# A change to a kernel

A Trainium2 kernel in Tile. Each change is traced through the code before it is run; then its result is given, and at the end why.

## The inputs

From the reference program:

~~~python
D_MODEL = 1024
BATCH = 1
SEQ = 512
DEPTH = 2
GRID_W = 64
CTX_LEN = 256
N_Q_HEADS = 8
N_KV_HEADS = 2
GQA_GROUP = N_Q_HEADS // N_KV_HEADS
HEAD_DIM = 128
ATTN_WIDTH = N_Q_HEADS * HEAD_DIM
KV_WIDTH = N_KV_HEADS * HEAD_DIM
ROPE_THETA = 10000.0
ROPE_FREQS = HEAD_DIM // 4
Q_BLOCK = 128
ATTN_SCALE = 1.0 / math.sqrt(HEAD_DIM)
GMLP_WIDTH = D_MODEL
GMLP_GROUPS = 4
GMLP_GROUP_DIM = GMLP_WIDTH // GMLP_GROUPS
CHUNK = 128
CONV_WIDTH = D_MODEL
CONV_KERNEL = 31
CONV_PAD = CONV_KERNEL // 2
N_BRANCHES = 3
D_FF = 4 * D_MODEL
EPS = 1e-6
Q_OFF = 0
K_OFF = Q_OFF + ATTN_WIDTH
V_OFF = K_OFF + KV_WIDTH
GU_OFF = V_OFF + KV_WIDTH
GV_OFF = GU_OFF + GMLP_WIDTH
CG_OFF = GV_OFF + GMLP_WIDTH
GATE_OFF = CG_OFF + 2 * CONV_WIDTH
IN_COLS = GATE_OFF + N_BRANCHES * D_MODEL
DEPTH_2 = 1
HEAD_DIM_2 = 64
GDN_HEADS = 6
GDN_CONV = 4
GDN_CHUNK = 64
GDN_WIDTH = GDN_HEADS * HEAD_DIM_2
NSA_HEADS = 6
NSA_KV_HEADS = 2
NSA_GROUP = NSA_HEADS // NSA_KV_HEADS
CMP_LEN = 32
WINDOW = 512
def setup_inputs(seed=0):
    out = dict(first_inputs(seed))
    for name, value in second_inputs(seed + 1).items():
        if name != "x":
            out[name + "_2"] = value
    return out
def setup_inputs(seed=0):
    import zlib
    import numpy as np
    out = dict(_drawn_inputs(seed))
    spreads = {}
    factors = {'ctx': 4.208,
     'q_norm_g': 8.0,
     'k_norm_g': 8.0,
     'conv_b': 7.147,
     'conv_norm_b': 8.0,
     'norm_mix_2': 5.479,
     'gdn_norm_2': 8.0,
     'nsa_q_norm_2': 8.0,
     'nsa_k_norm_2': 8.0,
     'cmp_pos_2': 6.276,
     'norm_ffn_2': 4.411}
    for name, (base, spread) in spreads.items():
        noise = np.random.default_rng([zlib.crc32(name.encode()), seed]).standard_normal(out[name].shape)
        drawn = base * np.exp(spread * noise) if base else spread * noise
        out[name] = __import__('jax').numpy.asarray(drawn.astype(out[name].dtype))
    for name, factor in factors.items():
        out[name] = (out[name] * factor).astype(out[name].dtype)
    return out
~~~

## The kernel

This version passes the check below. Parts that the changes do not touch are left out, as marked.

~~~python
import math
from contextlib import ExitStack
import numpy as np
import concourse.bass as bass
import concourse.tile as tile
from concourse import mybir
F32 = mybir.dt.float32
F32R = mybir.dt.float32r
AF = mybir.ActivationFunctionType
ALU = mybir.AluOpType
AX = mybir.AxisListType.X
PSUM = bass.MemoryType.PSUM
DRAM = bass.MemoryType.DRAM
P = 128
D = 1024
KT = 8
S = 512
NCTX = 256
EPS = 1e-6
CW = 256
Q0, K0, V0, GU0, GV0, CG0, CG1, GA0, GG0, GC0 = (
    0, 1024, 1280, 1536, 2560, 3584, 4608, 5632, 6656, 7680)
PC_MIXPRE, PC_MIXPOST, PC_FFPRE, PC_FFPOST, PC_CB, PC_CNG, PC_CNB, PC_GN = range(0, 64, 8)
PC_QN, PC_KN, PC_CONV, PC_ADAB = 64, 65, 66, 314
PC_N = 362
# ... lines 26 to 30 left out
    def __init__(self, b, n, T, dt, name, new=None):
        self.b, self.n, self.T, self.dt, self.name = b, n, T, dt, name
        self.new = new or b.t
        self.per = S // T
        self.tiles = {}
    def k(self, i):
        t = i // self.per
        if t not in self.tiles:
            self.tiles[t] = self.new(f"{self.name}{t}", self.dt)
        o = (i % self.per) * self.T
        return self.tiles[t][:, o:o + self.T]
class Cols:
    def __init__(self, fm, c0, c1):
        self.fm, self.c0, self.c1, self.T = fm, c0, c1, c1 - c0
    def k(self, i):
        return self.fm.k(i)[:, self.c0:self.c1]
class Tiles:
    def __init__(self, tiles):
        self.tiles, self.T = tiles, S
    def k(self, i):
        return self.tiles[i]
HALVES = ((0, 256), (256, 512))
NB = {"n": 5, "e": 2, "wr": 4, "wh": 4, "wl": 4, "gl": 3, "sm": 32, "t": 51}
class Parts:
    def __init__(self, b, n, T, dt, name, new=None):
        self.T = T
        self.parts = [FM(b, n, 256, dt, f"{name}{i}", new) for i in range(T // 256)]
    def cut(self, c0, c1):
        return [(self.parts[a // 256], a, a + 256) for a in range(c0, c1, 256)]
class Stream:
    def __init__(self, name, T, ctx):
        self.name, self.T, self.nt, self.ctx = name, T, T // P, ctx
        self.halves = HALVES if T == S else ((0, T),)
def advance(g, n=1):
    for _ in range(n):
        if next(g, "end") == "end":
            return False
    return True
def interleave(a, b, na, nb):
    la = lb = True
    while la or lb:
        la = la and advance(a, na)
        lb = lb and advance(b, nb)
class Builder:
    def __init__(self, es, tc, I):
        self.tc, self.nc, self.I = tc, tc.nc, I
# ... lines 77 to 79 left out
        self.cp = ent(tc.tile_pool(name="cp", bufs=1))
        self.wp = ent(tc.tile_pool(name="wp", bufs=2))
        self.sp = ent(tc.tile_pool(name="sp", bufs=4))
        self.tp = ent(tc.tile_pool(name="tp", bufs=NB["t"]))
        self.dp = ent(tc.tile_pool(name="dp", bufs=1, space=DRAM))
# ... lines 85 to 88 left out
    def nm(self, name):
        self.uid += 1
        return f"{name}_{self.uid}"
    def fy(self, name, dt=F32):
        return self.xp.tile([P, S], dt, tag="fy", bufs=self.nfy, name=self.nm(name))
    def t(self, name, dt=F32):
        return self.tp.tile([P, S], dt, tag="t", name=self.nm(name))
    def n(self, name, T=S, dt=F32):
        return self.sp.tile([P, S], dt, tag="n", bufs=NB["n"], name=self.nm(name))[:, 0:T]
    def e(self, name, T=S, dt=F32):
        return self.sp.tile([P, S], dt, tag="e", bufs=NB["e"], name=self.nm(name))[:, 0:T]
    def psum(self, name="g"):
        return self.ps.tile([P, 512], F32, tag="g", bufs=4, name=self.nm(name))
    def psum2(self, name="s"):
        if self.ps_y:
            return self.ps.tile([P, 512], F32, tag="y", bufs=4, name=self.nm(name))
        return self.ps.tile([P, 1024], F32, tag="s2", bufs=2, name=self.nm(name))
    def small(self, n, name="sm"):
        return self.sp.tile([P, 24], F32, tag="sm", bufs=NB["sm"], name=self.nm(name))[:, 0:n]
    def tick(self, w=1.0):
        if self.in_bg:
            return
        self.bg_acc += self.bg_rate * w
        while self.bg and self.bg_acc >= 1.0:
            self.bg_acc -= 1.0
            self.run_bg()
    def run_bg(self):
        self.in_bg = True
        self.bg.pop(0)()
        self.in_bg = False
    def flush_bg(self):
        while self.bg:
            self.run_bg()
        self.bg_acc = 0.0
    def keeping(self, load, passes=2, num=KT):
        kept = {}
        def run(number):
            n = NB["wh"] if number < passes - 1 else 0
            ks = list(range(num))[::-1] if number % 2 else list(range(num))
            for i, k in enumerate(ks):
                W = kept.pop(k, None)
                if W is None:
                    W = load(k)
                if i >= num - n:
                    kept[k] = W
                yield k, W
                del W
        return run
    def wload(self, ap, n=KT * P):
        nc = self.nc
        raw = self.wp.tile([P, KT * P], F32, tag="wr", bufs=NB["wr"], name=self.nm("wr"))[:, 0:n]
        nc.sync.dma_start(raw, ap)
        hi = self.wp.tile([P, KT * P], F32R, tag="wh", bufs=NB["wh"], name=self.nm("wh"))[:, 0:n]
        lo = self.wp.tile([P, KT * P], F32R, tag="wl", bufs=NB["wl"], name=self.nm("wl"))[:, 0:n]
        nc.scalar.copy(hi, raw)
        self.wcount += 1
        eng = nc.gpsimd if self.pool_share and self.wcount % self.pool_share == 0 else nc.vector
        eng.tensor_tensor(lo, raw, hi.bitcast(F32), ALU.subtract)
        return hi, lo
    def wload_t(self, ap):
        nc, r = self.nc, []
        raw = self.wp.tile([P, KT * P], F32, tag="wr", bufs=NB["wr"], name=self.nm("wr"))
        nc.sync.dma_start(raw, ap)
        for u in range(2):
            hi, lo = self.t("wth", F32R), self.t("wtl", F32R)
            self.split(raw[:, u * S:(u + 1) * S], hi, lo)
            r += [[w[:, k * P:(k + 1) * P] for w in (hi, lo)] for k in range(4)]
        return r
    def mm3(self, ps, a, b, start, stop):
        mm = self.nc.tensor.matmul
        mm(ps, a[0], b[0], start=start, stop=False)
        mm(ps, a[0], b[1], start=False, stop=False)
        mm(ps, a[1], b[0], start=False, stop=stop)
    def gemm(self, ps, W, act, n=P, ks=range(KT), first=0, last=KT - 1):
        for k in ks:
            w = W[k] if len(W) == KT else [w[:, k * n:(k + 1) * n] for w in W]
            self.mm3(ps, w, [x.k(k) for x in act], k == first, k == last)
    def wload_tok(self, ap):
        r = []
        for u in range(2):
            W = self.wload(ap[u])
            r += [[w[:, k * CW:(k + 1) * CW] for w in W] for k in range(4)]
        return r
    def gemm_tok(self, ps, W, act, j):
        for k in range(KT):
            self.mm3(ps, [x.k(k)[:, j * P:(j + 1) * P] for x in act], W[k], k == 0, k == KT - 1)
    def split(self, src, hi, lo):
        self.nc.scalar.copy(hi, src)
        self.nc.vector.tensor_sub(lo, src, hi.bitcast(F32))
    def colsum(self, acc, T, ps=None):
        ps = self.psum2("cs") if ps is None else ps
        for j in range(T // P):
            self.nc.tensor.matmul(ps[:, j:j + 1], acc[:, j * P:(j + 1) * P], self.ones, start=True, stop=True)
        return ps[:, :T // P]
    def rsqrt(self, ss, n, scale, post=None, rows=P):
        nc = self.nc
        v = self.small(n)[0:rows]
        nc.vector.tensor_scalar(v, ss, scale, EPS, op0=ALU.mult, op1=ALU.add)
        r = self.small(n)[0:rows]
        nc.gpsimd.tensor_tensor(r, v, self.mhalf[0:rows].to_broadcast([rows, n]), ALU.pow)
        if post is not None:
            r2 = self.small(n)[0:rows]
            nc.vector.tensor_scalar(r2, r, post, None, op0=ALU.mult)
            return r2
        return r
    def bcast(self, col, T, ps=None):
        ps = self.psum2("bc") if ps is None else ps
        for j in range(T // P):
            self.nc.tensor.transpose(ps[:, j * P:(j + 1) * P],
                                     col[:, j:j + 1].to_broadcast([P, P]), self.ident)
        return ps[:, :T]
    def add_sq(self, acc, src, k, tile, eng=None):
        nc = self.nc
        if k == 0:
            nc.scalar.activation(acc, src, AF.Square)
        else:
            sq = tile("sq", acc.shape[1])
            nc.scalar.activation(sq, src, AF.Square)
            (eng or nc.gpsimd).tensor_tensor(acc, acc, sq, ALU.add)
    def row_scale(self, acc, T):
        return self.rsqrt(self.colsum(acc, T), T // P, 1.0 / D)
    def norm_apply(self, x, T, bc, A, B, hi, lo, ks=range(KT)):
        nc = self.nc
        for k in ks:
            u = self.n("u", T)
            nc.vector.tensor_mul(u, x.k(k), bc)
            f = self.n("f", T)
            if B is None:
                nc.scalar.activation(hi.k(k), u, AF.Copy, scale=A[:, k:k + 1])
                nc.gpsimd.tensor_scalar(f, u, A[:, k:k + 1], 1.0, op0=ALU.mult, op1=ALU.mult)
            else:
                nc.scalar.activation(hi.k(k), u, AF.Identity, scale=A[:, k:k + 1], bias=B[:, k:k + 1])
                nc.gpsimd.tensor_scalar(f, u, A[:, k:k + 1], B[:, k:k + 1], op0=ALU.mult, op1=ALU.add)
            nc.vector.tensor_tensor(lo.k(k), f, hi.k(k).bitcast(F32), ALU.subtract)
    def new_act(self, T, name, n=KT):
        return [FM(self, n, T, F32R, name + "h"), FM(self, n, T, F32R, name + "l")]
    def load_x(self, dram, T, name):
        x = FM(self, KT, T, F32, name)
        per = S // T
        for k in range(0, KT, per):
            x.k(k)
            self.nc.sync.dma_start(x.tiles[k // per], dram[:, k * T:(k + per) * T])
        return x
    def load_half(self, x, dram, i):
        T = dram.shape[1] // KT
        src = dram.rearrange("p (k t) -> p k t", t=T)
        for k in range(0, KT, 2):
            x.k(k)
            self.nc.sync.dma_start(x.tiles[k // 2].rearrange("p (k t) -> p k t", t=256),
                                   src[:, k:k + 2, i * 256:i * 256 + 256])
    def store_half(self, x, dram, i):
        T = dram.shape[1] // KT
        dst = dram.rearrange("p (k t) -> p k t", t=T)
        for k, t in x.tiles.items():
            self.nc.sync.dma_start(dst[:, 2 * k:2 * k + 2, i * 256:i * 256 + 256],
                                   t.rearrange("p (k t) -> p k t", t=256))
    def store_x(self, x, dram):
        for i, t in x.tiles.items():
            self.nc.sync.dma_start(dram[:, i * S:(i + 1) * S], t)
    def setup(self):
        nc, I = self.nc, self.I
        self.mhalf = self.cp.tile([P, 1], F32, name="mhalf")
        nc.vector.memset(self.mhalf, -0.5)
        self.ones = self.cp.tile([P, 1], F32, name="ones")
        nc.vector.memset(self.ones, 1.0)
        self.ident = self.cp.tile([P, P], F32, name="ident")
        nc.sync.dma_start(self.ident, I["ident"])
        self.c2 = self.cp.tile([P, 91], F32, name="c2")
        nc.sync.dma_start(self.c2, I["c2"])
        self.nm2 = self.c2[:, 75:91]
    def setup_layers(self, pool):
        nc, I = self.nc, self.I
        self.lp = pool
        self.cc = pool.tile([P, 2 * KT], F32, name="cc")
        nc.sync.dma_start(self.cc, I["cc"])
        sc = pool.tile([P, 2 * KT], F32, name="scc")
        nc.scalar.activation(sc, self.cc, AF.Silu)
        self.st = pool.tile([P, KT, 32], F32, name="adast")
        nc.vector.memset(self.st, 0.0)
        nc.vector.tensor_copy(self.st[:, :, 0:2], sc.rearrange("p (k v) -> p k v", v=2))
        self.pcol, self.mod, self.wsT, self.bsb = [], [], {}, {}
        for l in range(2):
            pc = pool.tile([P, PC_N], F32, name=f"pcol{l}")
            nc.sync.dma_start(pc, I["pcol"][l])
            self.pcol.append(pc)
            self.mod.append(pool.tile([P, 12, 2, 4], F32, name=f"mod{l}"))
    def setup_rope(self):
        nc, I, pool = self.nc, self.I, self.lp
        self.cos = pool.tile([P, S], F32, name="cos")
        self.sin = pool.tile([P, S], F32, name="sin")
        nc.sync.dma_start(self.cos, I["cos"])
        nc.sync.dma_start(self.sin, I["sin"])
    def setup_gmlp(self, l):
        nc, I, pool = self.nc, self.I, self.xp
        ws = pool.tile([P, 4, P], F32, tag="wsT", bufs=1, name=self.nm("wsT"))
        nc.sync.dma_start(ws, I["gmlp_wsT"][l])
        self.wsT[l] = ws
        bb = pool.tile([P, 4, P], F32, tag="bsb", bufs=1, name=self.nm("bsb"))
        nc.sync.dma_start(bb.rearrange("p a b -> p (a b)"),
                          I["gmlp_bs"][l].rearrange("a b -> (a b)").partition_broadcast(P))
        self.bsb[l] = bb
    def ada_jobs(self, l, c0, c1):
        nc = self.nc
        jobs = []
        v = {}
        def chunk(c, g):
            if g == 0:
                v[c] = self.psum("ada")[:, 0:CW]
            raw = self.wp.tile([P, KT * P], F32, tag="wr", bufs=NB["wr"], name=self.nm("wr"))
            nc.sync.dma_start(raw, self.I["ada_w"][l, c, g])
            for u in range(2):
                for h in range(2):
                    r = slice(64 * u + 32 * h, 64 * u + 32 * h + 32)
                    nc.tensor.matmul(v[c][r], self.st[:, 2 * g + u, :], raw[:, (2 * u + h) * CW:(2 * u + h + 1) * CW],
                                     start=(g == 0), stop=(g == 3))
        def row(c):
            r = self.lp.tile([P, CW], F32, tag="adarow", bufs=2, name=self.nm("adarow"))
            nc.vector.tensor_copy(r, v[c])
            v[c] = r
        def end(c):
            ps = self.psum("adat")[:, 0:CW]
            for b in range(2):
                nc.tensor.transpose(ps[:, b * P:(b + 1) * P], v[c][:, b * P:(b + 1) * P], self.ident)
            pv = ps.rearrange("p (b u h x) -> p h b u x", b=2, u=2, h=2)
            pc = self.pcol[l][:, PC_ADAB + 4 * c:PC_ADAB + 4 * c + 4]
            for x in range(2):
                dst = self.mod[l][:, c, x, :]
                for h in range(2):
                    nc.vector.tensor_reduce(dst[:, 2 * h:2 * h + 2], pv[:, h, :, :, x], AX, ALU.add)
                nc.vector.tensor_add(dst, dst, pc)
            del v[c]
        for c in range(c0, c1):
            for g in range(4):
                jobs.append(lambda c=c, g=g: chunk(c, g))
                if g == 1 and c > c0:
                    jobs.append(lambda c=c: end(c - 1))
            jobs.append(lambda c=c: row(c))
        return jobs + [lambda: None, lambda: end(c1 - 1)]
    def ada_slow_jobs(self, l):
        nc = self.nc
        v = {}
        def chunk(c, g):
            if g == 0:
                v[c] = [[self.acc(256, "adaacc") for _ in range(2)] for _ in range(2)]
            raw = self.wp.tile([P, KT * P], F32, tag="wr", bufs=NB["wr"], name=self.nm("wr"))
            nc.sync.dma_start(raw, self.I["ada_w"][l, c, g])
            for u in range(2):
                for s in range(2):
                    col = self.st[:, 2 * g + u, s:s + 1]
                    for a, w in zip(v[c][s], (raw[:, u * S:u * S + 256], raw[:, u * S + 256:u * S + S])):
                        if g == u == 0:
                            nc.vector.tensor_scalar(a, w, col, None, op0=ALU.mult)
                        else:
                            nc.vector.scalar_tensor_tensor(a, w, col, a, op0=ALU.mult, op1=ALU.add)
        def end(c):
            ps = self.psum("adat")
            for s in range(2):
                for b in range(4):
                    nc.tensor.matmul(ps[:, 4 * s + b:4 * s + b + 1], v[c][s][b // 2][:, b % 2 * P:b % 2 * P + P], self.ones,
                                     start=True, stop=True)
            for s in range(2):
                nc.vector.tensor_add(self.mod[l][:, c, s, :], ps[:, 4 * s:4 * s + 4],
                                     self.pcol[l][:, PC_ADAB + 4 * c:PC_ADAB + 4 * c + 4])
            del v[c]
        jobs = []
        for c in range(12):
            jobs += [lambda c=c, g=g: chunk(c, g) for g in range(4)] + [lambda c=c: end(c)]
        return jobs
    def vec(self, l, i, s):
        return self.mod[l][:, 2 * i:2 * i + 2, s, :]
    def fold(self, l, s, i, pc, plus_one, name):
        nc = self.nc
        r = self.lp.tile([P, KT], F32, tag=f"fold{s}_{i}", bufs=2, name=self.nm(name))
        g = self.pcol[l][:, pc:pc + KT].rearrange("p (a b) -> p a b", b=4)
        nc.vector.scalar_tensor_tensor(r.rearrange("p (a b) -> p a b", b=4), self.vec(l, i, s),
                                       1.0 if plus_one else 0.0, g, op0=ALU.add, op1=ALU.mult)
        return r
    def shift(self, l, s, i, name):
        r = self.lp.tile([P, KT], F32, tag=f"shift{s}_{i}", bufs=2, name=self.nm(name))
        self.nc.vector.tensor_copy(r.rearrange("p (a b) -> p a b", b=4), self.vec(l, i, s))
        return r
    def win(self, l, c0):
        return self.wload(self.I["w_in"][l, c0 // P, 0])
    def win_tok(self, l, c0):
        return self.wload_tok(self.I["w_in_t"][l, (c0 - GV0) // CW if c0 >= GV0 else 4])
    def rope(self, ps, T, t0, g):
        nc = self.nc
        a = self.n("ra", T)
        nc.scalar.activation(a, ps, AF.Copy, scale=g)
        r = self.n("rr", T)
        nc.scalar.activation(r[0:64], ps[64:128], AF.Copy, scale=g[64:128])
        nc.scalar.activation(r[64:128], ps[0:64], AF.Copy, scale=g[0:64])
        nc.vector.tensor_mul(a, a, self.cos[:, t0:t0 + T])
        nc.gpsimd.tensor_tensor(r, r, self.sin[:, t0:t0 + T], ALU.mult)
        nc.vector.tensor_add(a, a, r)
        return a
    def kv(self, st, l, h, c0, c1):
        nc, T = self.nc, c1 - c0
        hv = [Cols(x, c0, c1) for x in h]
        g = self.pcol[l][:, PC_KN:PC_KN + 1]
        K, V = self.new_act(T, "k" + st.name, 2), self.new_act(256, "v" + st.name, T // P)
        pend = []
        for m in range(2):
            ps = self.psum("k")[:, :T]
            self.gemm(ps, self.win(l, K0 + m * P), hv)
            sq = self.n("ksq", T)
            nc.scalar.activation(sq, ps, AF.Square)
            if st.ctx:
                a = self.n("ka", T)
                nc.scalar.activation(a, ps, AF.Copy, scale=g)
            else:
                a = self.rope(ps, T, c0, g)
            pend.append((a, sq))
            self.tick()
        W = self.win_tok(l, V0)
        for j in range(T // P):
            ps = self.psum("v")[:, :CW]
            self.gemm_tok(ps, W, hv, j)
            self.split(ps, V[0].k(j), V[1].k(j))
            if j == 0:
                ss = [self.colsum(sq, T) for _, sq in pend]
                rs = [self.rsqrt(x, T // P, 1.0 / P) for x in ss]
            self.tick()
        for m, (a, sq) in enumerate(pend):
            bc = self.bcast(rs[m], T)
            nc.vector.tensor_mul(a, a, bc)
            self.split(a, K[0].k(m), K[1].k(m))
        return K, V
    def attention(self, st, l, h, kvs, fill=()):
        nc, T, nqp = self.nc, st.T, st.nt // 2
        g = self.pcol[l][:, PC_QN:PC_QN + 1]
        O = FM(self, KT, T, F32, "o" + st.name)
        W = len(kvs) * 256
        nk = W // P
        vt = [[v.k(j) for v in V] for (K, V) in kvs for j in range(2)]
        qs, work = {}, {}
        def project(hd, part):
            if part == 0:
                qs[hd] = [self.psum("q")[:, :T], self.win(l, Q0 + hd * P)]
                self.gemm(*qs[hd], h, ks=range(0, 4))
                return
            ps, w = qs[hd]
            self.gemm(ps, w, h, ks=range(4, 8))
            sq = self.n("hsq", T)
            nc.scalar.activation(sq, ps, AF.Square)
            if st.ctx:
                a = self.n("qa", T)
                nc.scalar.activation(a, ps, AF.Copy, scale=g)
            else:
                a = self.rope(ps, T, 0, g)
            q = [self.t("qh", F32R)[:, :T], self.t("ql", F32R)[:, :T]]
            self.split(a, *q)
            qs[hd] = [q, sq]
        def stats(hd):
            q, sq = qs[hd]
            ss = self.colsum(sq, T, self.psum("cs"))
            qs[hd] = [q, self.rsqrt(ss, st.nt, 1.0 / P, post=1.0 / math.sqrt(P))]
        def scores(hd, qp):
            q, rq = qs[hd]
            Ps = []
            for qt in (2 * qp, 2 * qp + 1):
                s = self.psum2("sc")
                for i, (K, V) in enumerate(kvs):
                    self.mm3(s[:, i * 256:(i + 1) * 256], [x[:, qt * P:(qt + 1) * P] for x in q],
                             [x.k(hd // 4) for x in K], True, True)
                mx = self.small(1)
                nc.vector.tensor_reduce(mx, s[:, :W], AX, ALU.max)
                nb = self.small(1)
                nc.vector.tensor_scalar(nb, mx, rq[:, qt:qt + 1], -1.0, op0=ALU.mult, op1=ALU.mult)
                p = self.xp.tile([P, 768], F32, tag="p", bufs=4, name=self.nm("p"))
                sm = self.small(1)
                nc.scalar.activation(p[:, :W], s[:, :W], AF.Exp, bias=nb, scale=rq[:, qt:qt + 1], accum_out=sm)
                rc = self.small(1)
                nc.vector.reciprocal(rc, sm)
                nc.gpsimd.tensor_scalar(p[:, :W], p[:, :W], rc, 1.0, op0=ALU.mult, op1=ALU.mult)
                Ps.append(p)
            work[hd, qp] = Ps
        def turn(hd, qp):
            Ps = work[hd, qp]
            PT = []
            for kp in range(nk // 2):
                tp = self.psum("pt")
                for i in range(2):
                    for j in range(2):
                        nc.tensor.transpose(tp[:, i * 256 + j * P:i * 256 + (j + 1) * P],
                                            Ps[j][:, (2 * kp + i) * P:(2 * kp + i + 1) * P], self.ident)
                pt = [self.t("pth", F32R), self.t("ptl", F32R)]
                self.split(tp, *pt)
                PT.append(pt)
            work[hd, qp] = PT
        def values(hd, qp):
            PT = work.pop((hd, qp))
            kv = hd // 4
            ov = self.psum("ov")[:, :256]
            for kt in range(nk):
                o = (kt % 2) * 256
                self.mm3(ov, [v[:, kv * P:(kv + 1) * P] for v in vt[kt]], [x[:, o:o + 256] for x in PT[kt // 2]],
                         kt == 0, kt == nk - 1)
            nc.scalar.copy(O.k(hd)[:, qp * 256:(qp + 1) * 256], ov)
        units = [(hd, qp) for hd in range(8) for qp in range(nqp)]
        n = len(units)
        lt, lv = (1, 3) if nqp == 2 else (2, 3)
        first = -3 * nqp
        for t in range(first, n + lv):
            if 0 <= t < n:
                scores(*units[t])
            hd, part = divmod(t + 2 * nqp, nqp)
            if nqp == 2:
                if 0 <= hd < 8:
                    project(hd, part)
                if part == 0 and 0 <= hd - 1 < 8:
                    stats(hd - 1)
            else:
                if 0 <= hd < 8:
                    project(hd, 0)
                    project(hd, 1)
                if 0 <= hd - 1 < 8:
                    stats(hd - 1)
            if 0 <= t - lv < n:
                values(*units[t - lv])
            if 0 <= t - lt < n:
                turn(*units[t - lt])
            if t in (-1, 0) and fill:
                fill.pop(0)()
        return O
    def split_fm(self, x, n, T, name):
        r = self.new_act(T, name, n)
        for k in range(n):
            self.split(x.k(k), r[0].k(k), r[1].k(k))
        return r
    def branch(self, st, l, h, act, wname, gate0, merged, ahead, out=None):
        nc, T = self.nc, st.T
        sg = FM(self, KT, T, F32, "sg")
        def gate(k):
            pg = self.psum("pg")[:, :T]
            self.gemm(pg, self.win(l, gate0 + k * P), h)
            nc.scalar.activation(sg.k(k), pg, AF.Sigmoid)
            self.tick()
        for k in range(ahead):
            gate(k)
        act = act()
        for k in range(KT):
            pb = self.psum("pb")[:, :T]
            self.gemm(pb, self.wload(self.I[wname][l, k, 0]), act)
            if wname == "w_attn_o":
                nc.vector.tensor_mul(merged.k(k), pb, sg.k(k))
            else:
                nc.vector.tensor_mul(sg.k(k), pb, sg.k(k))
                nc.gpsimd.tensor_tensor(merged.k(k), merged.k(k), sg.k(k), ALU.add)
            if out:
                self.split(merged.k(k), out[0].k(k), out[1].k(k))
            self.tick()
            if k + ahead < KT:
                gate(k + ahead)
    def gmlp(self, st, l, h):
# ... lines 544 to 546 left out
        for c in range(4):
            W = self.win_tok(l, GV0 + c * CW)
# ... lines 549 to 557 left out
        for j in range(st.nt):
            s1 = self.small(1)
            nc.vector.tensor_reduce(s1, ss[j], AX, ALU.add)
            rs = self.rsqrt(s1, 1, 1.0 / D)
            for x in range(2):
# ... lines 563 to 565 left out
        def finish(k, u):
# ... lines 567 to 572 left out
            nc.vector.scalar_tensor_tensor(v.rearrange("p (a b) -> p a b", b=P),
                                           sv.rearrange("p (a b) -> p a b", b=P),
                                           self.pcol[l][:, PC_GN + k:PC_GN + k + 1], bs,
                                           op0=ALU.mult, op1=ALU.add)
            nc.gpsimd.tensor_tensor(u, u, v, ALU.mult)
            self.split(u, act[0].k(k), act[1].k(k))
# ... lines 579 to 589 left out
    def conv_jobs(self, st, l, h, Y):
# ... lines 591 to 593 left out
        for k in range(KT):
            gls = []
            def proj(k=k, gls=gls):
                gl = self.xp.tile([P, S + 30], F32, tag="gl", bufs=NB["gl"], name=self.nm("gl"))
                nc.gpsimd.memset(gl[:, 0:15], 0.0)
                nc.gpsimd.memset(gl[:, 15 + T:30 + T], 0.0)
                p2 = self.psum("c2")[:, :T]
                self.gemm(p2, self.win(l, CG1 + k * P), h)
                sg = self.e("csg", T)
                nc.scalar.activation(sg, p2, AF.Sigmoid)
                p1 = self.psum("c1")[:, :T]
                self.gemm(p1, self.win(l, CG0 + k * P), h)
                nc.vector.tensor_mul(gl[:, 15:15 + T], p1, sg)
                gls.append(gl)
            jobs.append(proj)
            for j in range(31):
                def tap(k=k, j=j, gls=gls):
                    w = pc[:, PC_CONV + j * KT + k:PC_CONV + j * KT + k + 1]
                    src = gls[0][:, j:j + T]
                    if j == 0:
                        nc.vector.tensor_scalar(Y.k(k), src, w, pc[:, PC_CB + k:PC_CB + k + 1],
                                                op0=ALU.mult, op1=ALU.add)
                    else:
                        nc.vector.scalar_tensor_tensor(Y.k(k), src, w, Y.k(k), op0=ALU.mult, op1=ALU.add)
                jobs.append(tap)
        order = [jobs[0], jobs[32]]
# ... lines 620 to 628 left out
        def mean():
            acc = self.n("cacc", T)
            nc.vector.tensor_add(acc, Y.k(0), Y.k(1))
            for k in range(2, KT):
                nc.vector.tensor_add(acc, acc, Y.k(k))
            v["ss"] = acc
        def center():
            mu = self.small(st.nt)
            nc.vector.tensor_scalar(mu, self.colsum(v["ss"], T), 1.0 / D, None, op0=ALU.mult)
            v["mu"] = mu
        def square():
            bc = self.bcast(v["mu"], T)
            acc = self.n("cacc2", T)
            for k in range(KT):
                nc.vector.tensor_sub(Y.k(k), Y.k(k), bc)
                self.add_sq(acc, Y.k(k), k, self.n, nc.vector if st.ctx else None)
            v["acc"] = acc
        def scale():
            v["rs"] = self.row_scale(v["acc"], T)
        def bcast():
            v["bc"] = self.bcast(v["rs"], T)
        def apply(k):
            nc.vector.tensor_mul(Y.k(k), Y.k(k), v["bc"])
            nc.scalar.activation(Y.k(k), Y.k(k), AF.Silu, scale=pc[:, PC_CNG + k:PC_CNG + k + 1],
                                 bias=pc[:, PC_CNB + k:PC_CNB + k + 1])
            self.split(Y.k(k), act[0].k(k), act[1].k(k))
        def first():
            bcast()
            for k in range(4):
                apply(k)
        nop = lambda: None
        return [mean, center, square, nop, nop, scale, first] + [lambda k=k: apply(k) for k in range(4, KT)]
    def acc(self, T, name="acc"):
        return self.sp.tile([P, 256], F32, tag="acc", bufs=4, name=self.nm(name))[:, 0:T]
    def norm_jobs(self, x, T, rs, A, B, hv):
        v = {}
        def step(k):
            if k == 0:
                v["bc"] = self.bcast(rs() if callable(rs) else rs, T)
            self.norm_apply(x, T, v["bc"], A, B, *hv, ks=(k,))
        return [lambda k=k: step(k) for k in range(KT)]
    def chain_jobs(self, y, T, acc, G, x, A, B, hv, done=None):
        nc = self.nc
        v = {}
        def a():
            v["r"] = self.row_scale(acc(), T)
        def b():
            bc = self.bcast(v["r"], T)
            v["acc"] = self.acc(T, "xacc")
            for k in range(KT):
                u = self.n("ru", T)
                nc.vector.tensor_mul(u, y.k(k), bc)
                nc.vector.scalar_tensor_tensor(x.k(k), u, G[:, k:k + 1], x.k(k), op0=ALU.mult, op1=ALU.add)
                self.add_sq(v["acc"], x.k(k), k, self.n, nc.vector if k == KT - 1 else None)
        def c():
            v["r"] = self.row_scale(v["acc"], T)
        def d():
            self.norm_apply(x, T, self.bcast(v["r"], T), A, B, *hv)
            if done:
                done()
        nop = lambda: None
        return [a, b, nop, nop, nop, c, d]
    def spread(self, jobs, units):
        self.flush_bg()
        self.bg = list(jobs)
        self.bg_rate = len(self.bg) / units + 1e-6 if units else 1.0
    def mixer(self, st, l, h, kvs, early=(), jobs=lambda: ()):
        nc, T = self.nc, st.T
        with self.tc.tile_pool(name=f"mx{st.name}{l}", bufs=1) as self.xp:
            Y = FM(self, KT, T, F32, "y" + st.name)
            conv = self.conv_jobs(st, l, h, Y)
            fill, conv = conv[:2], conv[2:]
            O = self.attention(st, l, h, kvs, fill)
# ... lines 702 to 719 left out
        def rest():
            self.spread(jobs(), 7.0 if st.ctx else None)
            return act
# ... lines 723 to 725 left out
    def ff(self, sts, hs, w1, w2, pre, tail, after, jobs=()):
# ... lines 727 to 730 left out
        def hidden(q):
            if q not in hids:
                if q < 3:
                    hids[q] = [self.new_act(st.T, "h" + st.name) for st in sts]
                else:
                    hids[q] = [[Parts(self, KT, st.T, F32R, f"h{p}" + st.name) for p in "hl"] for st in sts]
            return hids[q]
# ... lines 738 to 752 left out
        def down(q, hid, k, W, si, c0, c1, acc=None, first=False):
            T = c1 - c0
# ... lines 755 to 780 left out
        def last(passes):
            load = self.keeping(lambda k: self.wload(w2(k, 3)), len(passes))
            for n, (si, a, b) in enumerate(passes):
                acc = self.acc(b - a, "facc")
                for i, (k, W) in enumerate(load(n)):
                    down(3, hids[3], k, W, si, a, b, acc, i == 0)
                    self.tick()
                self.spread(tail(si, a, b, ys[si].parts[a // 256], lambda acc=acc: acc), None)
        for q in range(4):
            for si in [list(range(len(sts)))] if q < 3 else [[s] for s in range(len(sts))][::-1]:
                for k in range(KT + extra if q < 2 else q * KT, (q + 1) * KT):
                    W = self.wload(w1(k))
# ... lines 793 to 797 left out
            if q < 3:
                hid = hids.pop(q)
                for k in range(KT):
                    W = self.wload(w2(k, q))
# ... lines 802 to 810 left out
    def first_block(self):
        nc, I = self.nc, self.I
        sx, sc = Stream("x", S, 0), Stream("c", NCTX, 1)
        dram = {n: self.dp.tile([P, KT * (S if n[0] == "x" else NCTX)], F32, name=n)
# ... lines 815 to 820 left out
        def stats(s, x, T):
            acc = self.n("acc", T)
            for k in range(KT):
                self.add_sq(acc, x.k(k), k, self.n, nc.vector)
            r = self.row_scale(acc, T)
            rs[s] = self.lp.tile([P, T // P], F32, name=f"rs{s}")
            nc.vector.tensor_copy(rs[s], r)
# ... lines 828 to 831 left out
        for l in range(2):
            last = l == 1
            A = [self.fold(l, s, 1, PC_MIXPRE, True, "A") for s in range(2)]
            B = [self.shift(l, s, 0, "B") for s in range(2)]
# ... lines 836 to 842 left out
                def more():
                    xs["x"] = self.load_x(I["xT"], S, "xi")
                    return [lambda: stats(0, xs["x"], S)]
# ... lines 846 to 901 left out
            def tail(si, c0, c1, y, acc):
                T = c1 - c0
# ... lines 904 to 918 left out
            def after():
                if last:
                    self.project_pre(h[0])
                    return
                for key, st, c in (("c", sc, (0, NCTX)), (0, sx, HALVES[0]), (1, sx, HALVES[1])):
                    if key == 1:
                        self.flush_bg()
                    kvs[key] = self.kv(st, 1, h[st.ctx], *c)
            with self.tc.tile_pool(name=f"ff{l}", bufs=1) as self.xp:
# ... lines 928 to 933 left out
    def setup2(self):
        nc, I, pool = self.nc, self.I, self.bp
        c = {}
        k2 = pool.tile([P, K2_N], F32, name="k2")
# ... lines 938 to 945 left out
        new = lambda n, w, k=4: pool.tile([P, k, w], F32, name=n)
        self.kq = [[pool.tile([P, 2, 256], F32, name=f"kq{p}{u}") for u in range(2)] for p in range(3)]
        self.us = new("us", 384)
        self.ksx = pool.tile([P, 32 + S], F32, name="ksx")
        self.vcm = pool.tile([P, P], F32, name="vcm")
# ... lines 951 to 953 left out
        self.ones2 = pool.tile([P, 2], F32, name="ones2")
# ... lines 955 to 957 left out
        self.rqn = [pool.tile([P, 16], F32, name=f"rqn{t}") for t in range(3)]
        self.zs, self.qz, self.pm, self.X2 = {}, {}, [None] * 2, [None] * 2
        nel = pool.tile([P, 6], F32, name="nel")
# ... lines 961 to 963 left out
    def kqv(self, p, t0, n):
        return self.kq[p][t0 // 256][:, :, t0 % 256:t0 % 256 + n]
    def conv2(self, ps, i):
        nc = self.nc
        col = lambda j: self.c2[:, j * 9 + i:j * 9 + i + 1]
        y, raw = self.t("gy"), self.n("graw")
        nc.scalar.copy(raw, ps)
        nc.scalar.activation(y, ps, AF.Copy, scale=col(3))
        for d in range(1, 4):
            nc.vector.scalar_tensor_tensor(y[:, d:], raw[:, 0:S - d], col(3 - d), y[:, d:], op0=ALU.mult, op1=ALU.add)
        if i < 3:
            for u in range(2):
# ... lines 976 to 979 left out
    def cmp_in(self, ps, i):
        self.X2[i] = self.t("x2").rearrange("p (h m) -> p h m", h=2)
        for hd in range(2):
            for par in range(2):
                dst = self.X2[i][par * 64:par * 64 + 64, hd, :]
                src = ps[hd * 64:hd * 64 + 64].rearrange("p (m e) -> p e m", e=2)[:, par, :]
                if hd == 0:
                    self.nc.scalar.copy(dst, src)
                else:
                    self.nc.vector.tensor_copy(dst, src)
    def nsa_q(self, ps, t):
        nc = self.nc
        sq = self.n("nsq")
        nc.scalar.activation(sq, ps, AF.Square)
        self.nsq[t] = sq
        z = [self.t("qz") for _ in range(2)]
        for x in range(2):
            a, b = (0, 64) if x == 0 else (64, 0)
            nc.gpsimd.memset(z[x][b:b + 64], 0.0)
            nc.scalar.activation(z[x][a:a + 64], ps[a:a + 64], AF.Copy, scale=self.c["c2"][a:a + 64, 36:37])
        self.qz[t] = z
    def nsa_q_stats(self, t):
        nc = self.nc
        tp = self.psum2("nqt")
        sq = self.nsq.pop(t)
        for j in range(4):
            nc.tensor.matmul(tp[:, 2 * j:2 * j + 2], sq[:, j * P:(j + 1) * P], self.ones2, start=True, stop=True)
        nc.vector.tensor_copy(self.rqn[t][:, 0:8], self.rsqrt(tp[:, 0:8], 8, 1.0 / 64, post=0.125))
        nc.vector.tensor_scalar(self.rqn[t][:, 8:16], self.rqn[t][:, 0:8], -1.0, None, op0=ALU.mult)
    def pool_in(self, ps, i):
# ... lines 1010 to 1012 left out
        for sh, a in ((1, 0), (2, 0), (4, 0), (8, 64)) if i else ((1, 0), (2, 64)):
# ... lines 1014 to 1016 left out
            nc.gpsimd.tensor_copy(nx[a:, 0:sh], cur[a:, 0:sh])
            nc.gpsimd.tensor_tensor(nx[a:, sh:], cur[a:, sh:], cur[a:, 0:S - sh], ALU.add)
            cur = nx
        m = self.t("pm")
# ... lines 1021 to 1024 left out
    def z_in(self, ps, i):
        self.zs[i] = self.t("z")
        self.nc.scalar.activation(self.zs[i], ps, AF.Silu)
    def small_cols(self, tv):
# ... lines 1029 to 1038 left out
        nc.scalar.activation(e, e, AF.Exp)
        nc.vector.tensor_scalar(u, e, 1.0, None, op0=ALU.add)
        nc.scalar.activation(l, u, AF.Ln)
        nc.vector.tensor_mul(l, l, e)
        nc.vector.tensor_scalar(u, u, -1.0, 2.0 ** -23, op0=ALU.add, op1=ALU.max)
        nc.vector.reciprocal(u, u)
        nc.vector.tensor_mul(l, l, u)
        nc.vector.scalar_tensor_tensor(g, x, 0.0, l, op0=ALU.max, op1=ALU.add)
        nc.vector.tensor_mul(g, g, b6(self.nel))
        self.graw = g
    def small_cols_sum(self):
        nc, c = self.nc, self.c
        fl = lambda a: a.rearrange("p j c -> p (j c)")
        ps2 = self.psum2("gc")
        nc.tensor.matmul(ps2[:, 0:24], c["tri"], fl(self.graw), start=True, stop=True)
        nc.vector.tensor_copy(fl(self.gc), ps2[:, 0:24])
        nc.scalar.activation(self.eg, self.gc, AF.Exp)
# ... lines 1056 to 1069 left out
    def project_pre(self, h):
        I = self.I
# ... lines 1072 to 1089 left out
    def project_first(self, h):
        I = self.I
        self.k_tok(h)
        for i in range(3):
            ps = self.psum("pj")
            self.gemm(ps, self.wload(I["w_in2"][i]), h)
            self.conv2(ps, i)
            if i == 0:
                self.small_cols_sum()
            if i == 1:
                self.small_cols_last()
    def project_rest(self, h):
        nc, I = self.nc, self.I
        def unit(i, f, x):
            ps = self.psum("pj")
            self.gemm(ps, self.wload(I["w_in2"][i]), h)
            f(ps, x)
# ... lines 1107 to 1125 left out
    def k_tok(self, h):
# ... lines 1127 to 1130 left out
        W = [[w[:, k * n:(k + 1) * n] for w in Wc] for Wc in self.Wk for k in range(Wc[0].shape[1] // n)]
        for j in range(4):
# ... lines 1133 to 1137 left out
            ss = self.small(4)
            nc.vector.tensor_reduce(ss, h64(sq), AX, ALU.add)
            r = self.rsqrt(ss, 4, 1.0 / 64)
            nc.vector.tensor_mul(h64(kn.k(j)), h64(ps[:, :CW]), r.unsqueeze(2).to_broadcast([P, 4, 64]))
        self.small_cols(tv)
    def kv_tok(self, h):
# ... lines 1144 to 1146 left out
        W = self.wload_tok(self.I["w_in2t"])
# ... lines 1148 to 1159 left out
    def compress(self, i):
# ... lines 1161 to 1173 left out
        for u in range(2):
            for v in range(2):
                raw = self.wp.tile([P, KT * P], F32, tag="wr", bufs=NB["wr"], name=self.nm("cw1"))
# ... lines 1177 to 1202 left out
        ss = self.small(2)[0:31]
        nc.vector.tensor_reduce(ss, h64(sq), AX, ALU.add)
        r = self.rsqrt(ss, 2, 1.0 / 64, rows=31)
        kc = self.n("kcn")[0:31, 0:P]
# ... lines 1207 to 1211 left out
    def gdn_prep(self):
# ... lines 1213 to 1219 left out
        def rows(p):
            tps = {}
            for what in "kqv":
# ... lines 1223 to 1233 left out
                ss = self.small(8)
                nc.vector.tensor_reduce(ss, h64(sq), AX, ALU.add)
                r = self.rsqrt(ss, 8, 1.0, post=None if what == "k" else 0.125)
                if what == "q":
# ... lines 1238 to 1305 left out
        def masked(g, lv, name, eng):
            uo = self.t(name)
            u = jh(self.U[g // 2])[:, :, g % 2, :].unsqueeze(2).to_broadcast([P, 4, 2, 64])
            m = c["lvl"][:, lv, :].rearrange("p (e b) -> p e b", e=2).unsqueeze(1).to_broadcast([P, 4, 2, 64])
            eng.tensor_tensor(e2(uo), u, m, ALU.mult)
            return uo
        def mm4(ps, a, b):
            for x in range(4):
                xs = slice(x * P, (x + 1) * P)
                nc.tensor.matmul(ps[:, xs], a[:, xs], b[:, xs], start=True, stop=True)
        def start(g):
            E[g] = masked(g, 0, "E", nc.vector)
            nc.gpsimd.tensor_tensor(p4(E[g]), m4(self.ident), p4(E[g]), ALU.subtract)
        def transpose(g):
            tp = self.psum("dt")
            for x in range(4):
                nc.tensor.transpose(tp[:, x * P:(x + 1) * P], E[g][:, x * P:(x + 1) * P], self.ident)
            Dm[g] = self.t("D")
            nc.scalar.copy(Dm[g], tp)
        uo, X = {}, {}
        def level(g, lv):
            px = self.psum("X")
            mm4(px, uo.pop((lv, g)), Dm.pop(g))
            X[g] = self.t("X")
            nc.scalar.copy(X[g], px)
        def update(g, lv):
            pe = self.psum("XE")
            mm4(pe, X[g], E[g])
            nc.vector.tensor_sub(E[g], E[g], pe)
            del X[g]
        self.wT, self.kd = {}, {}
        two = lambda a, p: a[:, :, 2 * p:2 * p + 2].unsqueeze(3).to_broadcast([P, 4, 2, 64])
        def solve(p):
            kg = self.t("kg")
            nc.gpsimd.tensor_tensor(jh(kg), jh(self.kh[p]), two(self.eg, p), ALU.mult)
            self.kd[p] = self.t("kd")
            nc.gpsimd.tensor_tensor(jh(self.kd[p]), jh(self.kh[p]), two(self.ekd, p), ALU.mult)
            del self.kh[p]
            return kg
# ... lines 1345 to 1391 left out
    def gdn_scan(self):
# ... lines 1393 to 1400 left out
        state = lambda: self.bp.tile([P, 384], F32, tag="S", bufs=3, name=self.nm("S"))
# ... lines 1402 to 1404 left out
        def out1(j, po):
            o = oT[j] = self.t("oT")[:, 0:384]
            nc.vector.tensor_mul(h64(o), h64(po[:, 0:384]), bc(self.rq[:, j, :]))
            sq = self.n("osq", 384)
            nc.scalar.activation(sq, o, AF.Square)
            ss = self.small(6)
            nc.vector.tensor_reduce(ss, h64(sq), AX, ALU.add)
            ro = self.rsqrt(ss, 6, 1.0 / 64)
            nc.vector.tensor_mul(h64(o), h64(o), bc(ro))
# ... lines 1414 to 1456 left out
    def out2(self, k, src):
        hi, lo = self.t("y2h", F32R), self.t("y2l", F32R)
        self.split(src, hi, lo)
        self.y2[0][k], self.y2[1][k] = hi, lo
    def nsa(self):
# ... lines 1462 to 1465 left out
        wide = lambda tag, n: self.wp.tile([P, KT * P], F32, tag=tag, bufs=NB[tag], name=self.nm(n))
# ... lines 1467 to 1516 left out
        def block(n, b, i, kt):
            if i == 1:
                return pr[n][2][:, b * 256 + kt * P:b * 256 + (kt + 1) * P]
            o = {3: 0, 2: 512, 0: 896}[i]
            return pr[n][b][:, o + kt * P:o + (kt + 1) * P]
        GROUPS = [[(0, 0)], [(0, 1), (0, 3)], [(1, 0)], [(1, 1), (1, 3)], [(0, 2), (1, 2)], "c"]
# ... lines 1523 to 1580 left out
    def pool_mix(self):
        nc, c = self.nc, self.c
        for i in range(2):
            ps = self.psum("pmx")
            nc.tensor.matmul(ps, c["poolw"][:, i, :], self.pm[i], start=True, stop=True)
            f = self.n("pf")
            nc.scalar.activation(f, ps, AF.Copy, scale=c["c2"][:, 73 + i:74 + i])
            self.out2(6 + i, f)
    def mix2(self):
        nsa = self.nsa()
        inv = self.gdn_inverse()
        while advance(inv, 2):
            advance(nsa, 1)
        self.pool_mix()
        scan = self.gdn_scan()
        while advance(scan, 2):
            advance(nsa, 1)
        while advance(nsa, 1):
            pass
    def second_block(self, h, xin, out):
        nc, I = self.nc, self.I
        sx = Stream("x", S, 0)
        xd = self.dp.tile([P, KT * S], F32, name="x5")
        self.y2 = [{}, {}]
        with self.tc.tile_pool(name="bp", bufs=1) as self.bp:
# ... lines 1606 to 1625 left out
            def scale(acc=acc, v=v):
                v["r"] = self.row_scale(acc, 256)
            def apply(x=x, v=v, i=i, c0=c0, c1=c1):
                self.norm_apply(x, 256, self.bcast(v["r"], 256), self.nm2[:, KT:], None,
                                *[Cols(z, c0, c1) for z in h2])
                self.store_half(x, xd, i)
# ... lines 1632 to 1635 left out
        def tail(si, c0, c1, y, acc):
            i = c0 // 256
            x = FM(self, KT, 256, F32, f"xo{i}")
            self.load_half(x, xd, i)
            for k in range(KT):
                nc.vector.tensor_add(x.k(k), x.k(k), y.k(k))
            self.store_half(x, out, i)
            return []
        self.y2 = None
        with self.tc.tile_pool(name="ff2", bufs=1) as self.xp:
            self.ff([sx], [h2], lambda n: I["w_ff1_2"][n, 0], lambda n, q: I["w_ff2_2"][n, q], pre, tail,
                    lambda: None)
def build(tc, I, out):
    with ExitStack() as es:
        b = Builder(es, tc, I)
        b.setup()
        with tc.tile_pool(name="lp", bufs=1) as lp:
            b.ps_y = False
            with tc.tile_pool(name="ps", bufs=4, space=PSUM) as b.ps:
                b.setup_layers(lp)
                h, xd = b.first_block()
        b.ps_y = True
        with tc.tile_pool(name="ps2", bufs=4, space=PSUM) as b.ps:
            b.second_block(h, xd, out)
def _chunks(w):
    *lead, K, N = w.shape
    n = len(lead)
    w = w.reshape(*lead, K // D, KT, P, N // P, P)
    ax = list(range(n)) + [n + 3, n, n + 2, n + 1, n + 4]
    return np.ascontiguousarray(w.transpose(ax)).reshape(*lead, N // P, K // D, P, KT * P)
def _chunks_tok(w):
    *lead, K, N = w.shape
    n = len(lead)
    w = w.reshape(*lead, 2, 4, P, N // CW, CW)
    ax = list(range(n)) + [n + 3, n, n + 2, n + 1, n + 4]
    return np.ascontiguousarray(w.transpose(ax)).reshape(*lead, N // CW, 2, P, KT * P)
def _cols(v):
    v = np.asarray(v)
    return np.swapaxes(v.reshape(*v.shape[:-1], v.shape[-1] // P, P), -1, -2)
def _fm(x):
    T, N = x.shape
    return np.ascontiguousarray(x.T.reshape(N // P, P, T).transpose(1, 0, 2)).reshape(P, -1)
def _rope_tables():
    f = np.float32
    row = np.repeat(np.arange(S // 64), 64).astype(f)
    col = np.tile(np.arange(64), S // 64).astype(f)
    inv = (f(10000.0) ** (-np.arange(32, dtype=f) / f(32))).astype(f)
    ang = np.concatenate([row[:, None] * inv, col[:, None] * inv], axis=-1).astype(f)
    c, s = np.cos(ang).T.astype(f), np.sin(ang).T.astype(f)
    return np.concatenate([c, c], 0), np.concatenate([-s, s], 0)
def layout(i):
# ... lines 1687 to 1696 left out
    L = 2
# ... lines 1698 to 1737 left out
    same = (a[:, None] // 64) == (a[None] // 64)
# ... lines 1739 to 1763 left out
def kernel(**inputs):
# ... lines 1765 to 1768 left out
    for name, a in layout(inputs).items():
        arrays[f"in_{name}_dram"] = a
        aps[name] = nc.dram_tensor(f"in_{name}_dram", a.shape, mybir.dt.from_np(a.dtype), kind="ExternalInput").ap()
    out = nc.dram_tensor("out_0_dram", (P, KT * S), F32, kind="ExternalOutput").ap()
# ... lines 1773 to 1778 left out
~~~

## The check

Each version is built for the chip and then run in the instruction-level simulator with its race detector on. The run must end, and the outputs must be finite and agree with the reference within bounds. A version can fail by a data race, a semaphore race, a deadlock, NaN or inf, wrong values, a read of memory that it has not written, or a refusal by the build. The simulator fills memory that was never written with NaN and refuses most reads of bytes that still belong to an earlier tile. Tile gives a tile its slot at its first write; tiles of one tag take their slots in the order in which the code first writes them, while other ready work may be reordered; a deadlock over slots is found when the kernel is built.

## Change 1, to the kernel above

~~~diff
--- before.py
+++ after.py
@@ -337,9 +337,11 @@
                     col = self.st[:, 2 * g + u, s:s + 1]
                     for a, w in zip(v[c][s], (raw[:, u * S:u * S + 256], raw[:, u * S + 256:u * S + S])):
                         if g == u == 0:
-                            nc.vector.tensor_scalar(a, w, col, None, op0=ALU.mult)
+                            nc.gpsimd.tensor_scalar(a, w, col, 1.0, op0=ALU.mult, op1=ALU.mult)
                         else:
-                            nc.vector.scalar_tensor_tensor(a, w, col, a, op0=ALU.mult, op1=ALU.add)
+                            t = self.acc(256, "adat")
+                            nc.gpsimd.tensor_scalar(t, w, col, 1.0, op0=ALU.mult, op1=ALU.mult)
+                            nc.gpsimd.tensor_tensor(a, a, t, ALU.add)
         def end(c):
             ps = self.psum("adat")
             for s in range(2):
~~~

### Trace

1. The diff has one hunk, inside `chunk` of `ada_slow_jobs`.
 - The `g == u == 0` branch moves from `nc.vector.tensor_scalar(a, w, col, None, ...)` to `nc.gpsimd.tensor_scalar(a, w, col, 1.0, op0=ALU.mult, op1=ALU.mult)`. It touches the accumulator `a`, a 256-column slice `w` of `raw` (tag `wr`), and a `[P, 1]` column of `self.st`.
 - The other branch loses the fused Vector multiply-add. It gains `t = self.acc(256, "adat")` from pool `sp`, tag `acc`, then a GpSimd multiply into `t` and a GpSimd add of `t` into `a`. No PSUM bank or hand-written semaphore is touched.

2. Are the new operands legal on GpSimd? `a` and `t` come from `self.sp`, `raw` from `self.wp`, and `st` from the `lp` pool, all in SBUF. The PSUM page of the Trainium skill bars GpSimd from PSUM; no operand here is in PSUM. The form "column, 1.0, mult, mult" is the one `scores` uses on `p`. Shapes are `[128, 256]` for `a`, `t` and `w`, and `col` is `[128, 1]`. This closes on memory and shapes.

3. Is the arithmetic the same? First trip: `a = w * col * 1.0`. Later: `t = w * col`, then `a = a + t`. At most the rounding could differ. `self.st` is zeroed and filled in `setup_layers`, and `raw` is loaded by `nc.sync.dma_start(raw, ...)` before the loops. Values close.

4. Does the same-engine chain need ordering? `t` is written and then read by consecutive GpSimd instructions on the same partitions, and `a` likewise. The GPSIMD page warns only where a Pool instruction reads partitions that a different core wrote; here each core reads its own 16 partitions. Tile also tracks the dependency. This closes.

5. How many slots does tag `acc` have? `return self.sp.tile([P, 256], F32, tag="acc", bufs=4, name=self.nm(name))[:, 0:T]` gives four. The size and count are unchanged, so SBUF space does not grow.

6. How many tiles of that tag are live inside one column chunk `c`? At `g == 0`, `v[c] = [[self.acc(256, "adaacc") for _ in range(2)] for _ in range(2)]` makes four: call them a00, a01, a10, a11. Their first writes, with `g = 0, u = 0`, run in order: s = 0 writes a00 and a01; s = 1 writes a10 and a11. All four slots are now held, if no other `acc` tile was holding one already.

7. Next trip, `g = 0, u = 1, s = 0`, first accumulator: `t` is a fifth tile of tag `acc`. Its first write is `nc.gpsimd.tensor_scalar(t, w, col, 1.0, ...)`. Which slot can it take? It needs one of the four to be released, the oldest being a00.

8. When is a00 released? A release depends on all accessors of the tile. The accessors of a00 include `nc.gpsimd.tensor_tensor(a, a, t, ALU.add)` on this trip, the adds for g = 1, 2, 3, and the `nc.tensor.matmul(...)` in `end(c)` that reads `v[c][s][b // 2]`. The add on this trip reads `t`, whose first write is waiting for the slot. So the cycle is: write of `t` → release of an accumulator → add into that accumulator → write of `t`.

9. Could another accumulator release first? a01, a10 and a11 each have the same kind of add still to come at `u = 1`, and all four are read in `end(c)`. A middle trip (g = 2, u = 0) and the last (g = 3, u = 1) would each make four more `t` tiles while the four stay live. Could reordering save it? Tiles of one tag are first written in code order, and every later add depends on a `t` that has no slot. Other users of the tag, such as `facc` and `xacc`, can only take slots away. The four accumulators fill the tag by themselves.

10. In the unchanged code the same chunk uses exactly four slots: `scalar_tensor_tensor(a, w, col, a, ...)` needs no temporary. So bufs=4 fits there, and the fifth live tile is what the change adds.

11. Is `ada_slow_jobs` run? The call is not printed; `first_block` is partly left out. The function returns twelve column chunks that fill `self.mod[l]`, and the printed `acc` depth equals its four accumulators, so a call is likely but not shown. Any call meets step 8 in its first chunk.

12. Weighing: legality, values and ordering close. The slot cycle holds on every schedule once the jobs are traced, and is met while the kernel is being built, ahead of any simulated value. The forecast is a deadlock over the `acc` slots; the only way past it is an uncalled function.

Verdict before the run: it deadlocks (chance of passing: 4 in 100).

### Result

The version deadlocked.

~~~text
DeadlockException: Deadlock detected!
Tile wr_2366_12542 (needed by I-12543, InstDMACopy from kernel.py::140) is waiting for a slot of tag 'wr' of pool 'wp' (bufs=4); all of that tag's slots are held by wr_2327_12345, wr_2334_12393, wr_2345_12449, wr_2354_12475.
Tile adat_2328_12351 (needed by I-12352, InstTensorScalarPtr from kernel.py::343) is waiting for a slot of tag 'acc' of pool 'sp' (bufs=4); all of that tag's slots are held by adaacc_2323_12341, adaacc_2324_12342, adaacc_2325_12343, adaacc_2326_12344.
If the tiles on a line above must be live at the same time, raise bufs= for their tag or give some of them another tag.
  line 1775, in kernel: with tile.TileContext(nc, schedule_with_timeline_sim=True) as tc:
~~~

## Trying a fix

Steps 7 and 8 found it: adat_2328_12351 is the first `t`, and adaacc_2323_12341 to adaacc_2326_12344 are the four accumulators it waits on. The wr line follows: wr_2327_12345, numbered between them, is likely the first chunk's `raw`. The temporary needs slots outside `acc`.

~~~diff
--- before.py
+++ after.py
@@ -340,5 +340,5 @@
                             nc.gpsimd.tensor_scalar(a, w, col, 1.0, op0=ALU.mult, op1=ALU.mult)
                         else:
-                            t = self.acc(256, "adat")
+                            t = self.lp.tile([P, CW], F32, tag="adarow", bufs=2, name=self.nm("adat"))
                             nc.gpsimd.tensor_scalar(t, w, col, 1.0, op0=ALU.mult, op1=ALU.mult)
                             nc.gpsimd.tensor_tensor(a, a, t, ALU.add)
~~~

Each `t` now takes a slot of `adarow` and frees it at its own add, so four `acc` slots hold the accumulators as before. At most one `r` of `ada_jobs` is live between jobs, leaving one of two slots. The shape matches, so no space is added if `ada_jobs` is called, which is likely but unprinted; otherwise 2 KiB per partition is new. Work moved to GpSimd keeps its tracked order and its values to within rounding. Chance of passing: 88 in 100.

The patched version passed the check.

The run confirms that the temporaries fit in `adarow` and that no second fault was hidden; the patched version was not run on a chip. The patch cures the fault and keeps all the work the change moved to GpSimd. Whether `ada_jobs` is called, so that no space is added, was a guess at left-out lines, and passing does not settle it. No other printed place needs mending.

## Why change 1 failed

The rule, from the description of the check and the message, is that a tile takes its slot at its first write and waits when all slots of its tag are held. A temporary therefore cannot share a full tag with tiles whose own release waits on it. In the passing kernel before the change, `scalar_tensor_tensor(a, w, col, a, ...)` needed no temporary, so four slots sufficed.

On a chip. The build stops while the instructions are being ordered, so no program exists and nothing reaches a chip.

The trace in hindsight. Steps 6 to 8 decided it. The count in step 9 stands on recount: each trip of one `g` and one `u` after the first makes four `t` tiles, two values of `s` times two slices. Step 11 rested on the left-out part of `first_block` for the call; the result settles it, since `adaacc` tiles were traced. The trace did not foresee the `wr` line, which reports a second blocked tag; the patched version left `wr` alone and passed, so it was no separate cause.

To carry over. When a fused in-place accumulation is split through a temporary, count the temporary against the slots of its tag while the accumulators are live; if they already fill `bufs` and the release of each one waits on that temporary's use, the temporary's first write can never get a slot.
